# A change to a kernel

A Trainium2 kernel in raw Bass. Each change is traced through the code before it is run; then its result is given, and at the end why.

## The inputs

From the reference program:

~~~python
D_MODEL = 1024
BATCH = 1
SEQ = 1024
DEPTH = 1
CHUNK = 64
Q_BLOCK = 128
PLE_DIM = 256
DEEPNORM_ALPHA = (2 * DEPTH) ** 0.25
DEEPNORM_BETA = (8 * DEPTH) ** -0.25
LN_EPS = 1e-5
RMS_EPS = 1e-6
MIX_WIDTH = D_MODEL
HEAD_DIM = 64
POOL_WIDTH = MIX_WIDTH // 4
POOL_GROUPS = 4
POOL_GROUP_DIM = POOL_WIDTH // POOL_GROUPS
POOL_WINDOWS = (2, 4, 8, 16)
SSD_WIDTH = 3 * MIX_WIDTH // 8
SSD_HEADS = SSD_WIDTH // HEAD_DIM
SSD_GROUPS = 2
SSD_STATE = 128
SSD_CONV = 4
SSD_XBC_WIDTH = SSD_WIDTH + 2 * SSD_GROUPS * SSD_STATE
SB_WIDTH = MIX_WIDTH - POOL_WIDTH - SSD_WIDTH
SB_HEADS = SB_WIDTH // HEAD_DIM
COL_POOL = 0
COL_Z = COL_POOL + POOL_WIDTH
COL_XBC = COL_Z + SSD_WIDTH
COL_DT = COL_XBC + SSD_XBC_WIDTH
COL_Q = COL_DT + SSD_HEADS
COL_K = COL_Q + SB_WIDTH
COL_V = COL_K + SB_WIDTH
IN_COLS = COL_V + SB_WIDTH
D_FF = ((8 * D_MODEL // 3 + 255) // 256) * 256
FFN_CONV = 3
kernel_name = 'hybrid_pool_ssd_stickbreak_deepnorm_trunk'
_drawn_inputs = setup_inputs
def setup_inputs(seed: int = 0) -> dict:
    key = jax.random.key(seed)
    ks = jax.random.split(key, 26)
    def nrm(k, shape, scale):
        return jax.random.normal(k, shape, jnp.float32) * scale
    dt0 = jnp.exp(jax.random.uniform(ks[6], (DEPTH, SSD_HEADS), jnp.float32, np.log(1e-3), np.log(1e-1)))
    return {
        'x': nrm(ks[0], (BATCH, SEQ, D_MODEL), 1.0),
        'p': nrm(ks[1], (DEPTH, BATCH, SEQ, PLE_DIM), 1.0),
        'w_in': nrm(ks[2], (DEPTH, D_MODEL, IN_COLS), D_MODEL ** -0.5),
        'pool_w': nrm(ks[3], (DEPTH, POOL_GROUPS, POOL_GROUP_DIM, POOL_GROUP_DIM), POOL_GROUP_DIM ** -0.5),
        'pool_scale': 1.0 + nrm(ks[4], (DEPTH, POOL_WIDTH), 0.1),
        'ssd_conv_w': nrm(ks[5], (DEPTH, SSD_CONV, SSD_XBC_WIDTH), SSD_CONV ** -0.5),
        'ssd_conv_b': nrm(ks[7], (DEPTH, SSD_XBC_WIDTH), 0.01),
        'ssd_dt_bias': dt0 + jnp.log(-jnp.expm1(-dt0)),
        'ssd_a_log': jnp.log(jax.random.uniform(ks[8], (DEPTH, SSD_HEADS), jnp.float32, 1.0, 16.0)),
        'ssd_d': 1.0 + nrm(ks[9], (DEPTH, SSD_HEADS), 0.1),
        'ssd_norm_w': 1.0 + nrm(ks[10], (DEPTH, SSD_WIDTH), 0.05),
        'w_out': nrm(ks[11], (DEPTH, MIX_WIDTH, D_MODEL), MIX_WIDTH ** -0.5 * DEEPNORM_BETA),
        'ln1_g': 1.0 + nrm(ks[12], (DEPTH, D_MODEL), 0.05),
        'ln1_b': nrm(ks[13], (DEPTH, D_MODEL), 0.01),
        'ffn_w_up': nrm(ks[14], (DEPTH, D_MODEL, 2 * D_FF), D_MODEL ** -0.5),
        'ffn_conv_w': nrm(ks[15], (DEPTH, FFN_CONV, 2 * D_FF), FFN_CONV ** -0.5),
        'ffn_conv_b': nrm(ks[16], (DEPTH, 2 * D_FF), 0.01),
        'ffn_w_down': nrm(ks[17], (DEPTH, D_FF, D_MODEL), D_FF ** -0.5 * DEEPNORM_BETA),
        'ln2_g': 1.0 + nrm(ks[18], (DEPTH, D_MODEL), 0.05),
        'ln2_b': nrm(ks[19], (DEPTH, D_MODEL), 0.01),
        'ple_w_gate': nrm(ks[20], (DEPTH, D_MODEL, D_MODEL), D_MODEL ** -0.5),
        'ple_w_proj': nrm(ks[21], (DEPTH, PLE_DIM, D_MODEL), PLE_DIM ** -0.5 * DEEPNORM_BETA),
    }
def setup_inputs(seed=0):
    import zlib
    import numpy as np
    out = dict(_drawn_inputs(seed))
    spreads = {}
    factors = {'pool_scale': 2.836,
     'ssd_conv_b': 8.0,
     'ssd_d': 2.94,
     'ssd_norm_w': 3.986,
     'ln1_b': 5.434,
     'ffn_conv_b': 8.0,
     'ln2_b': 5.693}
    for name, (base, spread) in spreads.items():
        noise = np.random.default_rng([zlib.crc32(name.encode()), seed]).standard_normal(out[name].shape)
        drawn = base * np.exp(spread * noise) if base else spread * noise
        out[name] = __import__('jax').numpy.asarray(drawn.astype(out[name].dtype))
    for name, factor in factors.items():
        out[name] = (out[name] * factor).astype(out[name].dtype)
    return out
~~~

## The kernel

This version passes the check below. Parts that the changes do not touch are left out, as marked.

~~~python
from contextlib import ExitStack
import numpy as np
import concourse.bass as bass
from concourse import mybir
F32 = mybir.dt.float32
F32R = mybir.dt.float32r
I32 = mybir.dt.int32
SIGN = -2 ** 31
ALU = mybir.AluOpType
ACT = mybir.ActivationFunctionType
P = 128
D = 1024
S = 1024
HALF = 512
KT = D // P
MT = S // P
# ... lines 17 to 23 left out
FF_TILES = FF // P
PER_CHUNK = 2
CHUNKS = FF_TILES // PER_CHUNK
# ... lines 27 to 56 left out
RINGS = 3
RING_OF = {}
# ... lines 59 to 134 left out
for _s, _ps in enumerate(BY_STEP):
    for _it, _part, _parts in _ps:
        if _it[0] == "tile" and _it[2] == 0 and _part == 0:
            STARTS[IN_TILES.index(_it[1])] = _s
# ... lines 139 to 145 left out
for _name in H_TILES[:7]:
    CONV_AT.append(max([evacuated_at(("tile", _name)) + 1] + [t[-1] + GATE_LAG for t in TAPS_AT[-1:]]))
    TAPS_AT.append([s for s in range(CONV_AT[-1] + 1, NTICK) if s not in SPLIT_AT][:CONV - 1])
GATE_AT = [t[-1] + 1 for t in TAPS_AT]
for _name in H_TILES[7:10]:
# ... lines 151 to 157 stand in the diff
FULL = ([(o, 0) for o in OPERANDS] + [(d, 0) for d in (D0A, D1A, D0B, D1B)] + [(A22, 0)]
        + [(o, 1) for o in OPERANDS + (A22,)])
TAIL_OPS = ([(o, 0) for o in OPERANDS + (A22,)] + [(o, 1) for o in OPERANDS + (A22,)]
            + [(d, k) for k in range(2) for d in (D0A, D1A, D0B, D1B)])
PRODUCTS = {A11: 1, S1: 2, S2: 3, S3: 4, A12: 5, S4: 6, A22: 7}
LASTC = CHUNKS - 1
X_BANK, Y_BANK = (4, 2), (0, 6)
DOWN_BANKS, LAST_BANKS = (6, 7, 2, 3), (4, 5, 0, 1)
def ops(c):
    return TAIL_OPS if c == LASTC else FULL
def position(c, o, pp):
    return ops(c).index((o, pp))
def lo_count(c, o, pp):
    return len(FULL) * (c - 1) + position(c, o, pp) + 1
def product_count(c, o, pp):
    return 14 * (c - 1) + 7 * pp + PRODUCTS[o]
# ... lines 174 to 178 left out
TAIL = TASKS.index("rm0")
# ... lines 180 to 190 left out
def build(nc, ctx, a, out):
# ... lines 192 to 200 left out
    def sem(name):
        return ctx.enter_context(nc.semaphore(name))
# ... lines 203 to 212 left out
    st = put("ln_stats", [P, MT, 16])
# ... lines 214 to 224 left out
    def over(name, shape, first, dt=F32, of=0):
        assert first + (4 * int(np.prod(shape[1:])) + of * kb) / (4 * kb) <= 28, name
        return put(name, shape, dt, slot0 + (4 * first + of) * kb)
# ... lines 228 to 251 left out
    acc = over("acc", [P, KT, S], 0)
# ... lines 253 to 261 left out
    t1h, t1l = over("t1_hi", [P, 4, HALF], 21, F32R), over("t1_lo", [P, 4, HALF], 23, F32R)
    t2h, t2l = over("t2_hi", [P, 4, HALF], 11, F32R), over("t2_lo", [P, 4, HALF], 13, F32R)
    t4h, t4l = over("t4_hi", [P, 4, HALF], 15, F32R), over("t4_lo", [P, 4, HALF], 17, F32R)
    cf = over("conv_ff", [P, 2, S], 19)
    hh = [over("h_hi%d" % i, [P, S], (25, 26)[i], F32R) for i in range(2)]
# ... lines 267 to 272 stand in the diff
    lnb = over("ln2_bias", [P, D], 12)
    on = over("o_norm", [P, 4, D], 15)
    ps = ctx.enter_context(nc.psum_tensor("ps", [P, 8, HALF], F32))
    def two(i):
        return ps[:, 2 * i:2 * i + 2, :].rearrange("p b n -> p (b n)")
    def scores(hd):
        return two(1 + hd)
# ... lines 280 to 282 left out
    def table(name):
        return tab[:, TABLES.index(name), :]
# ... lines 285 to 320 left out
    y_norm, t_full, x1_done, x1_split = sem("y_norm"), sem("t_full"), sem("x1_done"), sem("x1_split")
    u_full, u_free, sig_done = sem("u_full"), sem("u_free"), sem("sig_done")
    t_made, t_hi, t_lo, n1_read = sem("t_made"), sem("t_hi"), sem("t_lo"), sem("n1_read")
    sum_done, op_hi_done, op_lo_done = sem("sum_done"), sem("op_hi_done"), sem("op_lo_done")
    prod_full, p1_done, combined = sem("prod_full"), sem("p1_done"), sem("combined")
# ... lines 326 to 335 stand in the diff
        eng.wait_ge(barrier, 4 * k)
    def wait_evacuated(eng, p):
        eng.wait_ge(p_free[p % 2], p // 2 + 1)
    def bank_of(p):
        return ps[:, p if p < 4 else p % 2, :]
    def unit_place(n, lo):
        kind, i = UNITS[n]
        if kind == "x":
            return (xl if lo else xh)[:, i, :]
        if kind == "out":
            return (ol if lo else oh)[i][:, :]
        if kind == "p":
            return (pl if lo else ph)[:, i, :]
        if kind == "proj":
            return (pwl if lo else pwh)[:, i, :]
        return (wl if lo else wh)[:, RING_OF[n] % RINGS, :]
# ... lines 352 to 369 left out
        nc.scalar.activation(unit_place(n, False), unit_raw(n), ACT.Copy).then_inc(hi_done, 1)
    def lo(n, eng=nc.vector):
        eng.wait_ge(hi_done, n + 1)
        eng.tensor_tensor(unit_place(n, True), unit_raw(n), unit_place(n, False).bitcast(F32),
                                ALU.subtract).then_inc(split_done, 1)
# ... lines 375 to 380 stand in the diff
        return {A11: raw[:, raw_a, 0:HALF], A12: raw[:, raw_a, HALF:D], A22: raw[:, raw_b, HALF:D],
                S1: t0[:, :], S3: t0[:, :], S2: t1, S4: t1,
                D0A: dn_raw[:, 0, :], D0B: dn_raw[:, 0, :], D1A: dn_raw[:, 1, :], D1B: dn_raw[:, 1, :]}[o]
    def wait_op_raw(eng, c, o, pp, it):
# ... lines 385 to 388 left out
            eng.wait_ge(raw_in[raw_b], 16 * (loads_before[raw_b] + pair + 1) + 32 * it)
        elif o in (S1, S2, S3, S4):
            eng.wait_ge(sum_done, 4 * pair + (S1, S2, S3, S4).index(o) + 1 + 8 * it)
        else:
# ... lines 393 to 398 stand in the diff
        b = c if q >= 0 else c - 1
        o_, pp_ = ops(b)[q]
        if o_ in PRODUCTS:
            eng.wait_ge(prod_full, product_count(b, o_, pp_) + 14 * it)
        else:
            eng.wait_ge(dn_full, 16 * (b - 1 + pp_) + (8 if o_ in (D0A, D1A) else 16) + 16 * it)
    def op_hi(c, o, pp, it=0):
        wait_op_raw(nc.scalar, c, o, pp, it)
        wait_op_place(nc.scalar, c, o, pp, it)
        nc.scalar.activation(op_place(c, o, pp, False), op_raw(o), ACT.Copy).then_inc(op_hi_done, 1)
    def op_lo(c, o, pp, it=0):
        nc.vector.wait_ge(op_hi_done, lo_count(c, o, pp) + 18 * it)
        nc.vector.tensor_tensor(op_place(c, o, pp, True), op_raw(o), op_place(c, o, pp, False).bitcast(F32),
                                ALU.subtract).then_inc(op_lo_done, 1)
    def up_row(pp, r):
        b = (Y_BANK if r else X_BANK)[pp]
        return ps[:, b:b + 2, :].rearrange("p b n -> p (b n)")
# ... lines 416 to 421 left out
    def _(eng):
# ... lines 423 to 451 left out
        def load_up(c, pp, r, it=0):
# ... lines 453 to 455 left out
        def load_down(c, o, it=0):
# ... lines 457 to 465 left out
        with eng.Fori(0, CHUNKS - 2) as it:
            eng.wait_ge(op_lo_done, lo_count(1, S4, 0) + 18 * it)
            load_up(1, 1, 0, it)
            eng.wait_ge(op_lo_done, lo_count(1, D1A, 0) + 18 * it)
            load_down(0, D0B, it)
            eng.wait_ge(op_lo_done, lo_count(1, D1B, 0) + 18 * it)
            load_down(1, D0A, it)
            eng.wait_ge(op_lo_done, lo_count(1, A22, 0) + 18 * it)
            load_up(1, 1, 1, it)
            eng.wait_ge(op_lo_done, lo_count(1, S4, 1) + 18 * it)
            load_up(2, 0, 0, it)
            eng.wait_ge(op_lo_done, lo_count(1, A22, 1) + 18 * it)
            load_up(2, 0, 1, it)
        eng.wait_ge(op_lo_done, lo_count(LASTC, S4, 0))
        load_up(LASTC, 1, 0)
        eng.wait_ge(op_lo_done, lo_count(LASTC, A22, 0))
        load_up(LASTC, 1, 1)
        eng.wait_ge(prod_full, product_count(LASTC, S2, 1))
        eng.dma_start(lng[:, :], a["ln2_g"].partition_broadcast(P)).then_inc(ln_in, 16)
        eng.dma_start(lnb[:, :], a["ln2_b"].partition_broadcast(P)).then_inc(ln_in, 16)
        eng.wait_ge(op_lo_done, lo_count(LASTC, D1A, 0))
        load_down(LASTC - 1, D0B)
        eng.wait_ge(op_lo_done, lo_count(LASTC, D1B, 0))
        load_down(LASTC, D0A)
# ... lines 490 to 499 stand in the diff
    @block.tensor
    def _(eng):
        mm = nc.tensor.matmul
        def three(dst, w_hi, w_lo, x_hi, x_lo, first, last):
            mm(dst, w_hi, x_hi, start=first, stop=False)
            mm(dst, w_hi, x_lo, start=False, stop=False)
            return mm(dst, w_lo, x_hi, start=False, stop=last)
        def piece(it, part, parts):
            kind, name, h, p = it
            bank = bank_of(p)
            if part == 0 and p >= 4:
                wait_evacuated(eng, p - 2 if p >= 6 else p - 4)
            if kind == "tile":
                i = IN_TILES.index(name)
# ... lines 514 to 517 left out
                for kt in range(part * KT // parts, (part + 1) * KT // parts):
                    c = slice(kt * P, (kt + 1) * P)
                    s_ = slice(h * HALF, (h + 1) * HALF)
                    if name == "dt":
                        mm(bank, wh[:, slot, c], xh[:, kt, s_], start=kt == 0, stop=False)
                        last = mm(bank, wh[:, slot, c], xl[:, kt, s_], start=False, stop=kt == KT - 1)
# ... lines 524 to 539 left out
        def z_scores(n):
# ... lines 541 to 547 left out
            s_, qc = g % 2, slice(b * P, (b + 1) * P)
# ... lines 549 to 576 left out
        def values(i):
            _, _, g, k, kb = BANK_TASKS[i]
            eng.wait_ge(wt_out, i + 1)
            first = kb == 2 * k + 1
# ... lines 581 to 585 left out
            for hd in range(2):
                c = slice(2 * hd * P + (P if first else 0), (2 * hd + 2) * P)
                last = mm(ps[:, 7, c], vn[g % 2][:, kb, :], un[:, c], start=first and hd == 0, stop=True,
                          skip_group_check=True)
            last.then_inc(av_done, 1)
        for kt in range(KT):
            eng.wait_ge(split_done, UNIT[("x", kt)] + 1)
            c = slice(kt * P, (kt + 1) * P)
            for kind, name, h, p in PROLOGUE[:4]:
                s_ = slice(h * HALF, (h + 1) * HALF)
# ... lines 596 to 600 left out
        for it in PROLOGUE[4:]:
# ... lines 602 to 628 left out
        def out_rows(m, kts):
# ... lines 630 to 634 left out
            for kt in kts:
# ... lines 636 to 638 left out
                elif kt < 5:
                    eng.wait_ge(ssd_split, (3, 2, 4).index(kt) + 1)
# ... lines 641 to 645 left out
        for name in TASKS:
# ... lines 647 to 671 left out
            dst = bank_pair(name)
# ... lines 673 to 703 left out
            elif kind == "po":
                for h in range(2):
                    s_ = slice(h * HALF, (h + 1) * HALF)
                    last = mm(dst[:, s_], pool_w[:, i, :], ht[:, 10 + i, s_], start=True, stop=True)
            elif kind == "rm":
                for j in range(3):
# ... lines 710 to 712 left out
                    for h in range(2):
                        s_ = slice(h * HALF, (h + 1) * HALF)
                        last = mm(dst[:, s_], table("rms_%d" % j), cv[:, 3 + j, s_], start=j == 0, stop=j == 2)
            elif kind == "sp":
                for h in range(2):
                    s_ = slice(h * HALF, (h + 1) * HALF)
# ... lines 719 to 728 left out
        def back(m):
# ... lines 730 to 732 left out
            dst = two(2 + m % 2)
# ... lines 734 to 741 left out
        def column_tile(dst, slot, n, halves):
            eng.wait_ge(split_done, n + 1)
            for h in halves:
                s_ = slice(h * HALF, (h + 1) * HALF)
# ... lines 746 to 755 left out
        def proj_item(j):
            dst = two(ple_item("proj", j) % 2)
            c = slice(j * P, (j + 1) * P)
            for h in range(2):
                s_ = slice(h * HALF, (h + 1) * HALF)
# ... lines 761 to 784 left out
        def first_up(t):
            n = FFN0 + t
            dst, slot = up_row(t // 2, t % 2), RING_OF[n] % RINGS
# ... lines 788 to 791 left out
            elif t == 3:
                column_tile(dst, slot, n, (1,)).then_inc(n1_read, 1)
            column_tile(dst, slot, n, (0,) if t == 3 else (0, 1)).then_inc(u_full, 1)
        def product(c, o, pp, it=0):
            first, second = slice(0, HALF), slice(HALF, S)
            x, y = X_BANK[pp], Y_BANK[pp]
            bank, t_h, t_l = {
                A11: (x, mh[:, 0:4, first], ml[:, 0:4, first]), S1: (x + 1, t1h, t1l), S2: (y + 1, t2h, t2l),
                S3: (y, mh[:, 0:4, second], ml[:, 0:4, second]), A12: (x, mh[:, 4:8, first], ml[:, 4:8, first]),
                S4: (x + 1, mh[:, 4:8, second], ml[:, 4:8, second]), A22: (y, t4h, t4l)}[o]
            w_h, w_l = op_place(c, o, pp, False), op_place(c, o, pp, True)
            fresh = o in (A11, S1, S2, S3)
            eng.wait_ge(op_lo_done, lo_count(c, o, pp) + 18 * it)
            for kt in range(4):
                k = slice(kt * P, (kt + 1) * P)
                dst = ps[:, bank, :]
                mm(dst, w_h[:, k], t_h[:, kt, :], start=fresh and kt == 0, stop=False, skip_group_check=True)
# ... lines 809 to 831 stand in the diff
            product(c, S1, 0, it)
            eng.wait_ge(row_done, 4 * (c - 1) + 2 + 4 * it)
            if c == 1:
                eng.wait_ge(t_lo, 12)
            product(c, S2, 0, it)
# ... lines 837 to 843 left out
        def even_last(c, it=0):
            eng.wait_ge(combined, 10 * (c - 1) + 3 + 10 * it)
            product(c, A22, 0, it)
        def odd(c, it=0):
            if c == LASTC:
                eng.wait_ge(row_done, 4 * (c - 1) + 3)
            else:
                eng.wait_ge(dn_added, 16 * (c - 1) + 15 + 16 * it)
            product(c, A11, 1, it)
            if c < LASTC:
                eng.wait_ge(dn_added, 16 * (c - 1) + 16 + 16 * it)
            product(c, S1, 1, it)
            if c == LASTC:
                eng.wait_ge(row_done, 4 * (c - 1) + 4)
            product(c, S2, 1, it)
# ... lines 859 to 862 left out
            product(c, S4, 1, it)
            eng.wait_ge(combined, 10 * (c - 1) + 8 + 10 * it)
            product(c, A22, 1, it)
        def chunk(c, it=0):
            even(c, it)
# ... lines 868 to 879 stand in the diff
                eng.wait_ge(o_nrm, m - 1)
            for kt in range(KT):
                last = turn(two((1, 3)[m % 2])[:, kt * P:(kt + 1) * P], acc[:, kt, m * P:(m + 1) * P])
            last.then_inc(o_full, 1)
        for t in range(4):
            first_up(t)
        chunk(1)
        with eng.Fori(0, CHUNKS - 4) as it:
            chunk(2, it)
        chunk(LASTC - 1)
        even(LASTC)
# ... lines 891 to 903 stand in the diff
        act = nc.scalar.activation
        def evacuate(it):
            kind, name, h, p = it
            if kind == "sums":
                return
            eng.wait_ge(p_full, p + 1)
            bank = bank_of(p)
            s_ = slice(h * HALF, (h + 1) * HALF)
            if kind == "turn":
                dst = dtt[:, s_] if name == 3 else vn[0][:, 4 * h:4 * h + 4, :].rearrange("p m n -> p (m n)")
                act(dst, bank, ACT.Copy).then_inc(p_free[p % 2], 1)
            elif name in H_TILES:
# ... lines 916 to 919 left out
                act(ht[:, H_TILES.index(name), s_], bank, ACT.Copy).then_inc(p_free[p % 2], 1)
            elif name in TURNED:
                g = TURNED.index(name)
                if name == "v2":
                    eng.wait_ge(av_done, TASKS_A_PAIR)
                dst = dtt if name == "dt" else vt[g % 2]
                act(dst[:, s_], bank, ACT.Copy).then_inc(p_free[p % 2], 1)
            else:
                g = int(name[1])
                act((qh if name[0] == "q" else kh)[g % 2][:, s_], bank, ACT.Copy).then_inc(qkv_hi, 1)
# ... lines 930 to 934 left out
        for it in PROLOGUE[:4]:
# ... lines 936 to 938 left out
        for it in PROLOGUE[4:]:
# ... lines 940 to 948 left out
        def outputs(g, k):
# ... lines 950 to 952 left out
            act(sb[HEAD:P, g, q], ps[HEAD:P, 7, 2 * P:4 * P], ACT.Copy).then_inc(o_out, 1)
        for n in range(NTICK + LAG):
# ... lines 955 to 960 left out
            if n in TASK_AT:
# ... lines 962 to 964 left out
                act(pair(un[:, :]), pair(ps[:, 6, :]), ACT.Copy).then_inc(wt_out, 1)
# ... lines 966 to 1006 left out
        def task(name):
            eng.wait_ge(d_full, TASKS.index(name) + 1)
# ... lines 1009 to 1017 left out
        def exponents(h):
            eng.wait_ge(arg_done, h + 1)
            if h >= 4:
                eng.wait_ge(d_full, TASKS.index("yy0") + 1)
            elif h >= 2:
                eng.wait_ge(sb_split, 3)
                eng.wait_ge(d_full, TASKS.index("st3") + 1)
# ... lines 1025 to 1042 left out
        eng.wait_ge(d_full, TASKS.index("yy1") + 1)
# ... lines 1044 to 1068 left out
        for m in range(MT):
# ... lines 1070 to 1072 left out
            act(st[:, m, 15:16], st[:, m, 14:15], ACT.Sqrt).then_inc(v_sqrt, 1)
# ... lines 1074 to 1082 left out
        for j in range(KT):
# ... lines 1084 to 1087 left out
            act(sig[:, j % 2, :], two(item % 2), ACT.Sigmoid).then_inc(sig_done, 1)
# ... lines 1089 to 1094 left out
        def tap(c, pp, r, it=0):
# ... lines 1096 to 1100 left out
            if 2 * c + pp:
                eng.wait_ge(h_done, 2 * c + pp + 2 * it)
# ... lines 1103 to 1105 left out
        def silu(c, pp, it=0):
            eng.wait_ge(row_done, 4 * c + 2 * pp + 1 + 4 * it)
            act(cf[:, 0, :], cf[:, 0, :], ACT.Silu).then_inc(silu_ff, 1)
        def h_high(c, pp, it=0):
            eng.wait_ge(glu_done, 2 * c + pp + 1 + 2 * it)
            if 0 < c < LASTC:
                eng.wait_ge(dn_full, 16 * c + 16 * it)
            elif c == LASTC:
                eng.wait_ge(prod_full, product_count(c, S1, 1))
            act((h2h if c == LASTC else hh)[pp][:, :], cf[:, 0, :], ACT.Copy).then_inc(hh_done, 1)
        def p1_copy(c, pp, it=0):
            eng.wait_ge(prod_full, product_count(c, A11, pp) + 14 * it)
# ... lines 1118 to 1121 left out
            act(pu[:, 0, :], ps[:, X_BANK[pp], :], ACT.Copy).then_inc(p1_done, 1)
# ... lines 1123 to 1147 left out
        def chunk(c, it=0):
# ... lines 1149 to 1179 left out
        with eng.Fori(0, CHUNKS - 4) as it:
            chunk(2, it)
        chunk(LASTC - 1)
        c = LASTC
# ... lines 1184 to 1187 left out
        op_hi(c, S2, 1)
# ... lines 1189 to 1195 left out
        h_high(c, 0)
        op_hi(c, D0A, 0)
        op_hi(c, D1A, 0)
        tap(c, 1, 0)
        op_hi(c, D0B, 0)
        op_hi(c, D1B, 0)
        silu(c, 1)
# ... lines 1203 to 1214 stand in the diff
            act(on[:, m % 4, :], two((1, 3)[m % 2]), ACT.Identity, scale=st[:, m, 13:14],
                bias=st[:, m, 12:13]).then_inc(o_nrm, 1)
    @block.vector
    def _(eng):
        v = nc.vector
        chained = [0]
        def link(ins):
            chained[0] += 1
            ins.then_inc(dve_chain, 1)
            eng.wait_ge(dve_chain, chained[0])
        def evacuate(it):
            kind, name, h, p = it
            if kind == "sums":
                eng.wait_ge(p_full, p + 1)
                v.tensor_copy(sm[:, 6:8, :], ps[:, p % 2, 0:128].rearrange("p (k n) -> p k n", k=2)[:, :, 0:DTN]
                              ).then_inc(p_free[p % 2], 1)
                wait_evacuated(eng, p)
                v.tensor_tensor(sm[:, 8, :], sm[:, 7, :], sm[:, 6, :], ALU.subtract).then_inc(decay_done, 1)
            elif kind == "turn" and name == 3:
                wait_evacuated(eng, p)
                f = slice(4 * h * SSD_HEADS, 4 * (h + 1) * SSD_HEADS)
# ... lines 1236 to 1241 left out
            elif kind == "tile" and name[0] in "qk":
                g, s_ = int(name[1]), slice(h * HALF, (h + 1) * HALF)
                eng.wait_ge(qkv_hi, HI_ORDER.index((kind, name, h)) + 1)
                hi_, lo_ = (qh, ql) if name[0] == "q" else (kh, kl)
                v.tensor_tensor(lo_[g % 2][:, s_], bank_of(p), hi_[g % 2][:, s_].bitcast(F32),
                                ALU.subtract).then_inc(p_free[p % 2], 1)
# ... lines 1248 to 1258 left out
        for it in PROLOGUE[:4]:
# ... lines 1260 to 1262 left out
        for it in PROLOGUE[4:]:
            evacuate(it)
        def remains(n, hd):
# ... lines 1266 to 1272 left out
            v.tensor_tensor(w, w, z[:, 1:keys], ALU.mult).then_inc(w_done, 1)
        for n in range(NTICK + LAG):
# ... lines 1275 to 1294 left out
            for j, at in enumerate(TAPS_AT):
                if n in at:
# ... lines 1297 to 1299 left out
                    ins = v.scalar_tensor_tensor(out=cv[:, j, b:], in0=ht[:, j, :S - b],
# ... lines 1301 to 1309 left out
            if n == DT_AT + 2:
# ... lines 1311 to 1313 left out
                v.scalar_tensor_tensor(out=sm[:, 5, :], in0=sm[:, 3, :], scalar=-1.0, in1=sm[:, 4, :],
                                       op0=ALU.mult, op1=ALU.mult).then_inc(dt_v, 1)
        meet(eng, 1)
        def task(name):
            eng.wait_ge(d_full, TASKS.index(name) + 1)
# ... lines 1319 to 1324 left out
        for k in range(4):
            src, free = task("xt%d" % k)
            for c in range(2):
                ch = 2 * k + c
                ins = v.tensor_tensor(heads(xdt[:, ch, :]), heads(src[:, c * HALF:c * HALF + SSD_W]),
                                      per_head(3, ch), ALU.mult)
                (ins.then_inc(free, 1) if c else ins.then_inc(xdt_done, 1))
        def argument(h):
# ... lines 1333 to 1335 left out
            for c in range(MT):
                t = slice(c * P, (c + 1) * P)
                ins = v.scalar_tensor_tensor(out=tmp[:, t], in0=src[:, t],
# ... lines 1339 to 1341 left out
        def decayed(h):
# ... lines 1343 to 1347 left out
            v.tensor_tensor(c_, c_, cv[:, 5 + g, :], ALU.mult).then_inc(wt_done, 1)
        def gated(i):
            src, free = task("yy%d" % i)
            eng.wait_ge(silu_done, 10)
            v.scalar_tensor_tensor(out=cv[:, i, :], in0=cv[:, i, :], scalar=param("ssd_d", i), in1=src,
                                   op0=ALU.mult, op1=ALU.add).then_inc(free, 1)
            evacuated("yy%d" % i)
            v.tensor_tensor(cv[:, i, :], cv[:, i, :], ht[:, 7 + i, :], ALU.mult).then_inc(hg_done, 1)
        for g in range(PAIRS):
            v.tensor_copy(mh[:, 5 + g, :], sb[:, g, :]).then_inc(mixh, 1)
        for k in range(4):
            src, free = task("st%d" % k)
            for c in range(2 if k < 3 else 1):
# ... lines 1361 to 1364 left out
                ins = v.tensor_tensor(hs[:, ch + 1, :], hs[:, ch + 1, :], src[:, c * HALF:c * HALF + SSD_W], ALU.add)
# ... lines 1366 to 1384 left out
        for k in range(2):
            src, free = task("po%d" % k)
            eng.wait_ge(mixh, 4 + k)
            v.scalar_tensor_tensor(out=ml[:, k, :], in0=src, scalar=param("pool_scale", k),
                                   in1=mh[:, k, :].bitcast(F32), op0=ALU.mult, op1=ALU.subtract).then_inc(free, 1)
# ... lines 1390 to 1392 left out
        def normalised(k):
            i = (1, 0, 2)[k]
            src = task("sp%d" % i)[0] if k else tmp[:, :]
            v.scalar_tensor_tensor(out=cv[:, i, :], in0=cv[:, i, :], scalar=param("norm_w", i), in1=src,
                                   op0=ALU.mult, op1=ALU.mult).then_inc(nrm_done, 1)
        def mix_lo(k):
            i = (1, 0, 2)[k]
            eng.wait_ge(mixh, 6 + k)
            v.tensor_tensor(ml[:, 2 + i, :], cv[:, i, :], mh[:, 2 + i, :].bitcast(F32),
                            ALU.subtract).then_inc(ssd_split, 1)
        lo(UNIT[("out", 0)])
        src, free = task("rm0")
        v.tensor_scalar(tmp[:, :], src, 1.0 / (SSD_W // 2), RMS_EPS, ALU.mult, ALU.add).then_inc(var_done, 1)
        lo(UNIT[("out", 1)])
        eng.wait_ge(sqrt_done, 1)
        for h in range(2):
            s_ = slice(h * HALF, (h + 1) * HALF)
            v.reciprocal(tmp[:, s_], tmp[:, s_]).then_inc(rms_done, 1)
# ... lines 1411 to 1421 left out
        def statistics(m, rows):
            v.bn_stats(st[:, m, 0:6], rows[:, 0:HALF])
            link(v.bn_stats(st[:, m, 6:12], rows[:, HALF:D]))
            link(v.bn_aggr(st[:, m, 12:14], st[:, m, 0:12]))
            return v.tensor_scalar(st[:, m, 14:15], st[:, m, 13:14], LN_EPS, None, ALU.add)
        def split_x1(m):
# ... lines 1428 to 1430 left out
            v.tensor_tensor(ml[:, :, t], acc[:, :, t], mh[:, :, t].bitcast(F32), ALU.subtract).then_inc(x1_split, 1)
        for m in range(MT):
# ... lines 1433 to 1438 left out
            v.scalar_tensor_tensor(out=yn[:, m % 2, :], in0=xn[:, :], scalar=ALPHA, in1=two(m % 2),
                                   op0=ALU.mult, op1=ALU.add).then_inc(y_read, 1)
            eng.wait_ge(y_read, m + 1)
            statistics(m, yn[:, m % 2, :]).then_inc(v_eps, 1)
# ... lines 1443 to 1446 left out
            v.tensor_scalar(yn[:, m % 2, :], yn[:, m % 2, :], st[:, m, 12:13], st[:, m, 15:16], ALU.subtract,
                            ALU.mult).then_inc(y_norm, 1)
# ... lines 1449 to 1456 left out
        for j in range(KT):
            item = ple_item("proj", j)
            eng.wait_ge(sig_done, j + 1)
            if j < 4:
                eng.wait_ge(t_hi, j + 1)
                v.tensor_tensor(t1l[:, j, :], t0[:, :], t1h[:, j, :].bitcast(F32), ALU.subtract).then_inc(t_lo, 1)
            eng.wait_ge(u_full, item + 1)
            v.tensor_tensor(sig[:, j % 2, :], sig[:, j % 2, :], two(item % 2), ALU.mult).then_inc(u_free, 1)
            eng.wait_ge(u_free, 2 * j + 1)
            eng.wait_ge(t_made, 4 * min(j + 1, 4))
            v.scalar_tensor_tensor(out=acc[:, j, :], in0=acc[:, j, :], scalar=ALPHA, in1=sig[:, j % 2, :],
                                   op0=ALU.mult, op1=ALU.add).then_inc(u_free, 1)
# ... lines 1469 to 1471 left out
        def taps(c, pp, r, it=0):
            t = 2 * pp + r
            src = up_row(pp, r)
            w = PARAMS["ff_w"] + 3 * (4 * c + t)
            eng.wait_ge(row_tap, 4 * c + t + 1 + 4 * it)
            v.scalar_tensor_tensor(out=cf[:, r, 1:], in0=src[:, :S - 1], scalar=column(w + 1, 12, it),
                                   in1=cf[:, r, 1:], op0=ALU.mult, op1=ALU.add).then_inc(row_mid, 1)
            eng.wait_ge(row_mid, 4 * c + t + 1 + 4 * it)
            v.scalar_tensor_tensor(out=cf[:, r, 2:], in0=src[:, :S - 2], scalar=column(w, 12, it),
                                   in1=cf[:, r, 2:], op0=ALU.mult, op1=ALU.add).then_inc(row_done, 1)
        def glu(c, pp, it=0):
            eng.wait_ge(silu_ff, 2 * c + pp + 1 + 2 * it)
            eng.wait_ge(row_done, 4 * c + 2 * pp + 2 + 4 * it)
            v.tensor_tensor(cf[:, 0, :], cf[:, 0, :], cf[:, 1, :], ALU.mult).then_inc(glu_done, 1)
        def h_low(c, pp, it=0):
            eng.wait_ge(hh_done, 2 * c + pp + 1 + 2 * it)
            h_h, h_l = (h2h, h2l) if c == LASTC else (hh, hl)
            v.tensor_tensor(h_l[pp][:, :], cf[:, 0, :], h_h[pp][:, :].bitcast(F32), ALU.subtract).then_inc(h_done, 1)
        def combine(c, pp, step, it=0):
# ... lines 1491 to 1493 left out
            product = {1: S2, 2: S1, 3: S3, 4: S4, 5: A22}[step]
            eng.wait_ge(prod_full, product_count(c, product, pp) + 14 * it)
            if step == 1:
                eng.wait_ge(p1_done, 2 * (c - 1) + pp + 1 + 2 * it)
                ins = v.tensor_tensor(u2, p1, ps[:, y + 1, :], ALU.add)
            elif step == 2:
                eng.wait_ge(combined, n + 1 + 10 * it)
                ins = v.tensor_tensor(p1, u2, ps[:, x + 1, :], ALU.add)
            elif step == 3:
                eng.wait_ge(combined, n + 2 + 10 * it)
                ins = v.tensor_tensor(ps[:, y + 1, :], p1, ps[:, y, :], ALU.add)
            elif step == 4:
                ins = v.tensor_tensor(ps[:, x + 1, :], u2, ps[:, x + 1, :], ALU.add)
# ... lines 1507 to 1524 stand in the diff
            eng.wait_ge(t_hi, 10 + 2 * i)
            v.tensor_tensor(t4l[:, 2 * i:2 * i + 2, :], sum_4[i][:, :, :], t4h[:, 2 * i:2 * i + 2, :].bitcast(F32),
                            ALU.subtract).then_inc(t_lo, 2)
        taps(0, 0, 0)
        lo(FFN0 + 3)
        taps(0, 0, 1)
        glu(0, 0)
        h_low(0, 0)
        taps(0, 1, 0)
# ... lines 1534 to 1536 left out
        v.tensor_tensor(ml[:, 0:4, HALF:S], sum_t[1][:, :, :], mh[:, 0:4, HALF:S].bitcast(F32),
                        ALU.subtract).then_inc(t_lo, 4)
        taps(0, 1, 1)
        op_lo(1, S2, 0)
# ... lines 1541 to 1544 left out
        op_lo(1, D0A, 0)
        op_lo(1, D1A, 0)
        h_low(0, 1)
        def chunk(c, it=0):
            combine(c, 0, 1, it)
            combine(c, 0, 2, it)
            op_lo(c, D0B, 0, it)
            combine(c, 0, 3, it)
            op_lo(c, D1B, 0, it)
# ... lines 1554 to 1565 stand in the diff
            op_lo(c, S4, 1, it)
            taps(c, 0, 1, it)
            op_lo(c, A22, 1, it)
            glu(c, 0, it)
            h_low(c, 0, it)
# ... lines 1571 to 1575 left out
            op_lo(c + 1, S2, 0, it)
# ... lines 1577 to 1579 left out
            taps(c, 1, 0, it)
            combine(c, 1, 5, it)
            op_lo(c + 1, S4, 0, it)
            taps(c, 1, 1, it)
            if c + 1 < LASTC:
                op_lo(c + 1, D0A, 0, it)
            glu(c, 1, it)
            if c + 1 < LASTC:
                op_lo(c + 1, D1A, 0, it)
# ... lines 1589 to 1601 left out
        taps(c, 0, 0)
        op_lo(c, S2, 1)
# ... lines 1604 to 1606 left out
        taps(c, 0, 1)
# ... lines 1608 to 1612 left out
        h_low(c, 0)
        op_lo(c, D0A, 0)
        combine(c, 1, 3)
        op_lo(c, D1A, 0)
        combine(c, 1, 4)
        taps(c, 1, 0)
# ... lines 1619 to 1656 stand in the diff
        chained = [0]
        def link(ins):
            chained[0] += 1
            ins.then_inc(pool_chain, 1)
            eng.wait_ge(pool_chain, chained[0])
        def doubled(dst, src, k, rows, done=None):
            link(g.tensor_copy(dst[rows, :k], src[rows, :k]))
            ins = g.tensor_tensor(dst[rows, k:], src[rows, k:], src[rows, :S - k], ALU.add)
            if done is None:
                link(ins)
            else:
                ins.then_inc(done, 1)
        for j in range(10):
            eng.wait_ge(gate_done, j + 1)
            x = cv[:, j, :] if j < 7 else ht[:, j, :]
            g.tensor_tensor(x, x, ht[:, min(j, 6), :], ALU.mult).then_inc(silu_done, 1)
# ... lines 1673 to 1676 left out
        for ch in range(MT):
# ... lines 1678 to 1682 left out
            g.tensor_tensor(heads(xw[:, ch, :]), heads(xdt[:, ch, :]), per_head(8, ch),
                            ALU.mult).then_inc(xw_done, 1)
        every, upper = slice(0, P), slice(HEAD, P)
        def mean_and_rest(i):
            eng.wait_ge(pool_scaled, i + 1)
            link(g.tensor_tensor(pb[:, 0:16], pb[:, 0:16], table("pool_cnt")[:, 16 * i:16 * i + 16], ALU.mult))
            g.tensor_tensor(ht[:, 10 + i, :], pb[:, :], ht[:, 10 + i, :], ALU.subtract).then_inc(pooled, 1)
# ... lines 1690 to 1693 left out
        for k in range(PAIRS):
            eng.wait_ge(mixh, k + 1)
            g.tensor_tensor(ml[:, 5 + k, :], sb[:, k, :], mh[:, 5 + k, :].bitcast(F32),
                            ALU.subtract).then_inc(sb_split, 1)
# ... lines 1698 to 1707 left out
        for j in range(4):
            if j:
                eng.wait_ge(t_lo, j)
            g.tensor_tensor(t0[:, :], acc[:, j, hi_half], acc[:, j, lo_half], ALU.subtract).then_inc(t_made, 1)
            eng.wait_ge(t_made, 4 * j + 1)
            g.tensor_tensor(sum_t[0][:, j, :], acc[:, 4 + j, hi_half], t0[:, :], ALU.subtract).then_inc(t_made, 1)
            g.tensor_tensor(sum_t[1][:, j, :], acc[:, 4 + j, hi_half], acc[:, j, hi_half],
                            ALU.subtract).then_inc(t_made, 1)
            eng.wait_ge(t_made, 4 * j + 3)
            g.tensor_tensor(sum_4[j // 2][:, j % 2, :], acc[:, 4 + j, lo_half], sum_t[0][:, j, :],
                            ALU.subtract).then_inc(t_made, 1)
        def weight_sums(c, pp, it=0):
# ... lines 1720 to 1723 left out
            if n:
                eng.wait_ge(op_lo_done, lo_count(c if pp else c - 1, S3, 1 - pp) + 18 * it)
            g.tensor_tensor(t0[:, :], wb[:, 0:HALF], wb[:, HALF:D], ALU.add).then_inc(sum_done, 1)
            if n:
                eng.wait_ge(op_lo_done, lo_count(c if pp else c - 1, S4, 1 - pp) + 18 * it)
            eng.wait_ge(sum_done, n + 1 + 8 * it)
            g.tensor_tensor(t1, t0[:, :], wa[:, 0:HALF], ALU.subtract).then_inc(sum_done, 1)
            eng.wait_ge(op_lo_done, lo_count(c, S1, pp) + 18 * it)
            eng.wait_ge(sum_done, n + 2 + 8 * it)
            g.tensor_tensor(t0[:, :], wa[:, 0:HALF], wb[:, 0:HALF], ALU.subtract).then_inc(sum_done, 1)
            eng.wait_ge(op_lo_done, lo_count(c, S2, pp) + 18 * it)
            g.tensor_tensor(t1, wa[:, HALF:D], t1, ALU.subtract).then_inc(sum_done, 1)
        for pp in range(2):
            weight_sums(1, pp)
        with eng.Fori(0, CHUNKS - 3) as it:
            for pp in range(2):
                weight_sums(2, pp, it)
# ... lines 1741 to 1752 stand in the diff
    return w.reshape(KT, P, n, P).transpose(2, 1, 0, 3).reshape(n, P, D)
def _tables():
    i, j = np.arange(P)[:, None], np.arange(P)[None, :]
    one = lambda c: np.broadcast_to(c, (P, P)).astype(np.float32)
    cnt = np.ones((P, P), np.float32)
# ... lines 1758 to 1814 left out
~~~

## The check

Each version is built for the chip and then run in the instruction-level simulator with its race detector on. The run must end, and the outputs must be finite and agree with the reference within bounds. A version can fail by a data race, a semaphore race, a deadlock, NaN or inf, wrong values, a read of memory that it has not written, or a refusal by the build. The simulator fills memory that was never written with NaN and refuses most reads of bytes that still belong to an earlier tile.

## Change 1, to the kernel above

~~~diff
--- before.py
+++ after.py
@@ -151,7 +151,7 @@
     GATE_AT.append(max(evacuated_at(("tile", _name)) + 1, GATE_AT[-1] + 2))
 DT_AT = evacuated_at(("turn", 3)) + 1
 SUMS_AT = 2 + next(s for s, d in enumerate(DONE_AT) if any(it[0] == "sums" for it in d))
-GAIN_ON_VECTOR = (3, 5, 6, 7)
+QUARTER = 2 * P
 A11, S1, S2, S3, A12, S4, A22 = "a11", "s1", "s2", "s3", "a12", "s4", "a22"
 OPERANDS = (A11, S1, S2, S3, A12, S4)
 D0A, D1A, D0B, D1B = "d0a", "d1a", "d0b", "d1b"
@@ -267,6 +267,8 @@
     hl = [over("h_lo%d" % i, [P, S], (27, 10)[i], F32R) for i in range(2)]
     h2h = [over("last_h_hi%d" % i, [P, S], (21, 23)[i], F32R) for i in range(2)]
     h2l = [over("last_h_lo%d" % i, [P, S], (22, 24)[i], F32R) for i in range(2)]
+    last_h = over("last_w_hi", [P, 2, HALF], 13, F32R)
+    last_l = over("last_w_lo", [P, 2, HALF], 14, F32R)
     pu = over("partial", [P, 2, HALF], 8)
     dn_raw = over("down_raw", [P, 2, HALF], 9)
     lng = over("ln2_gain", [P, D], 11)
@@ -326,10 +328,9 @@
     row_tap, row_mid, row_done = sem("row_tap"), sem("row_mid"), sem("row_done")
     silu_ff, glu_done, hh_done, h_done = sem("silu_ff"), sem("glu_done"), sem("hh_done"), sem("h_done")
     dn_in, dn_full, dn_added = sem("dn_in"), sem("dn_full"), sem("dn_added")
-    ln_in, o_full, o_eps, o_sqrt, o_aff, o_nrm, o_gain, o_bias = (
-        sem("ln_in"), sem("o_full"), sem("o_eps"), sem("o_sqrt"), sem("o_aff"), sem("o_nrm"), sem("o_gain"),
-        sem("o_bias"))
-    o_last = sem("o_last")
+    ln_in, o_full, o_eps, o_sqrt, o_aff, o_nrm, o_bias = (
+        sem("ln_in"), sem("o_full"), sem("o_eps"), sem("o_sqrt"), sem("o_aff"), sem("o_nrm"), sem("o_bias"))
+    o_cent, o_last = sem("o_cent"), sem("o_last")
     stored = [sem("stored%d" % i) for i in range(4)]
     def meet(eng, k):
         eng.drain().then_inc(barrier, 1)
@@ -375,6 +376,8 @@
     raw_a, raw_b = (FFN0 + 4) % RAWS, (FFN0 + 5) % RAWS
     loads_before = [sum(1 for n, u in enumerate(UNITS) if u[0] != "x" and n % RAWS == r) for r in range(RAWS)]
     def op_place(c, o, pp, lo):
+        if c == LASTC and pp and o in (D0B, D1B):
+            return (last_l if lo else last_h)[:, (D0B, D1B).index(o), :]
         s_ = (position(c, o, pp) + 4) % 6
         return (wl if lo else wh)[:, s_ // 2, s_ % 2 * HALF:(s_ % 2 + 1) * HALF]
     def op_raw(o):
@@ -393,6 +396,9 @@
             eng.wait_ge(dn_in, 64 * (c - 1 + pp) + (32 if o in (D0A, D1A) else 64) + 64 * it)
     def wait_op_place(eng, c, o, pp, it):
         q = position(c, o, pp) - 6
+        if c == LASTC and pp and o in (D0B, D1B):
+            eng.wait_ge(prod_full, product_count(c, S2, 1))
+            return
         if c == 1 and q < 0:
             eng.wait_ge(u_full, 2 * KT + {0: 3, 1: 3, 2: 4, 3: 4, 4: 2, 5: 2}[q + 6])
             return
@@ -490,10 +496,10 @@
         eng.wait_ge(op_lo_done, lo_count(LASTC, D1A, 1))
         load_down(LASTC, D0B)
         for m in range(MT):
-            if m < MT - 1:
+            if m < MT - 2:
                 eng.wait_ge(o_bias, m + 1)
             else:
-                eng.wait_ge(o_last, 1)
+                eng.wait_ge(o_last, m - MT + 3)
             eng.dma_start(out[m * P:(m + 1) * P, :], on[:, m % 4, :]).then_inc(stored[m % 4], 16)
         for i in range(4):
             eng.wait_ge(stored[i], 16 * MT // 4)
@@ -809,23 +815,34 @@
                 mm(dst, w_h[:, k], t_l[:, kt, :], start=False, stop=False, skip_group_check=True)
                 last = mm(dst, w_l[:, k], t_h[:, kt, :], start=False, stop=kt == 3, skip_group_check=True)
             last.then_inc(prod_full, 1)
-        def down(c, k, pp, it=0):
-            j, h = (k // 2, k % 2) if pp == 0 else (k % 8, k // 8)
+        def down(c, k, it=0):
+            j, h = k // 2, k % 2
             s_, jc = slice(h * HALF, (h + 1) * HALF), slice(j % 4 * P, (j % 4 + 1) * P)
             if k == 0:
-                eng.wait_ge(h_done, 2 * (c + pp) + 2 * it)
-            if (pp == 0 and k % 8 == 0) or (pp == 1 and k in (0, 4)):
-                eng.wait_ge(op_lo_done, lo_count(c, D1A if j < 4 else D1B, pp) + 18 * it)
-            first = 16 * (c - 1 + pp)
-            if k >= 4 or pp:
-                eng.wait_ge(dn_added, first + k - 3 + 16 * it)
-            bank = (LAST_BANKS if c == LASTC else DOWN_BANKS)[k % 4]
-            h_h, h_l = (h2h, h2l) if pp else (hh, hl)
+                eng.wait_ge(h_done, 2 * c + 2 * it)
+            if k % 8 == 0:
+                eng.wait_ge(op_lo_done, lo_count(c, D1A if j < 4 else D1B, 0) + 18 * it)
+            if k >= 4:
+                eng.wait_ge(dn_added, 16 * (c - 1) + k - 3 + 16 * it)
             for i in range(2):
                 o = ((D0A, D1A), (D0B, D1B))[j // 4][i]
-                last = three(ps[:, bank, :], op_place(c, o, pp, False)[:, jc], op_place(c, o, pp, True)[:, jc],
-                             h_h[i][:, s_], h_l[i][:, s_], i == 0, i == 1)
+                last = three(ps[:, DOWN_BANKS[k % 4], :], op_place(c, o, 0, False)[:, jc], op_place(c, o, 0, True)[:, jc],
+                             hh[i][:, s_], hl[i][:, s_], i == 0, i == 1)
             last.then_inc(dn_full, 1)
+        def last_down(q, jp, k):
+            pp, i = divmod(k, 2)
+            h_h, h_l = (h2h, h2l) if pp else (hh, hl)
+            s_ = slice(q * QUARTER, (q + 1) * QUARTER)
+            for j in (2 * jp, 2 * jp + 1):
+                o = ((D0A, D1A), (D0B, D1B))[j // 4][i]
+                w_h, w_l = op_place(LASTC, o, pp, False), op_place(LASTC, o, pp, True)
+                jc = slice(j % 4 * P, (j % 4 + 1) * P)
+                dst = ps[:, LAST_BANKS[jp], j % 2 * QUARTER:(j % 2 + 1) * QUARTER]
+                mm(dst, w_h[:, jc], h_h[i][:, s_], start=k == 0 and j % 2 == 0, stop=False, skip_group_check=True)
+                mm(dst, w_h[:, jc], h_l[i][:, s_], start=False, stop=False, skip_group_check=True)
+                last = mm(dst, w_l[:, jc], h_h[i][:, s_], start=False, stop=k == 3, skip_group_check=True)
+            if k == 3:
+                last.then_inc(dn_full, 1)
         def even(c, it=0):
             eng.wait_ge(row_done, 4 * (c - 1) + 1 + 4 * it)
             product(c, A11, 0, it)
@@ -868,12 +885,12 @@
             for k in range(16):
                 if k == 0:
                     eng.wait_ge(row_done, 4 * (c - 1) + 4 + 4 * it)
-                down(c, k, 0, it)
+                down(c, k, it)
             even_last(c, it)
             odd(c, it)
         def turn_back(m):
-            if m in (0, MT // 2):
-                eng.wait_ge(dn_added, 16 * (CHUNKS - 1) + 8 + 8 * (m // 4))
+            if m % 2 == 0:
+                eng.wait_ge(dn_added, 16 * (LASTC - 1) + 4 * (m // 2 + 1))
             if m == 0:
                 eng.wait_ge(row_done, 4 * CHUNKS)
             elif m >= 2:
@@ -891,13 +908,28 @@
         even_last(LASTC)
         odd(LASTC)
         eng.wait_ge(row_done, 4 * LASTC + 2)
-        for k in range(16):
-            down(LASTC, k, 0)
-        for k in range(16):
-            if k in (9, 10, 12, 13):
-                turn_back((9, 10, 12, 13).index(k))
-            down(LASTC, k, 1)
-        for m in range(MT // 2, MT):
+        eng.wait_ge(h_done, 2 * LASTC)
+        for jp in range(4):
+            if jp in (0, 2):
+                eng.wait_ge(op_lo_done, lo_count(LASTC, D1B if jp else D1A, 0))
+            last_down(0, jp, 0)
+            last_down(0, jp, 1)
+        eng.wait_ge(h_done, 2 * LASTC + 1)
+        for jp in range(4):
+            if jp in (0, 2):
+                eng.wait_ge(op_lo_done, lo_count(LASTC, D1B if jp else D1A, 1))
+            last_down(0, jp, 2)
+        eng.wait_ge(h_done, 2 * LASTC + 2)
+        for jp in range(4):
+            last_down(0, jp, 3)
+        for q in range(1, 4):
+            for jp in range(4):
+                eng.wait_ge(dn_added, 16 * (LASTC - 1) + 4 * (q - 1) + jp + 1)
+                for k in range(4):
+                    last_down(q, jp, k)
+                if jp in (0, 2):
+                    turn_back(2 * q - 2 + jp // 2)
+        for m in range(MT - 2, MT):
             turn_back(m)
     @block.scalar
     def _(eng):
@@ -1203,12 +1235,14 @@
         tap(c, 1, 1)
         op_hi(c, D0A, 1)
         op_hi(c, D1A, 1)
-        h_high(c, 1)
         op_hi(c, D0B, 1)
         op_hi(c, D1B, 1)
+        h_high(c, 1)
         for m in range(MT):
             eng.wait_ge(o_eps, m + 1)
             act(st[:, m, 15:16], st[:, m, 14:15], ACT.Sqrt).then_inc(o_sqrt, 1)
+            if m >= MT - 2:
+                continue
             eng.wait_ge(o_aff, m + 1)
             if m >= 4:
                 eng.wait_ge(stored[m % 4], 16 * (m // 4))
@@ -1507,18 +1541,26 @@
             else:
                 ins = v.tensor_tensor(ps[:, y, :], u2, ps[:, y, :], ALU.add)
             ins.then_inc(combined, 1)
-        def add_down(c, pp, ks, it=0):
-            first = 16 * (c - 1 + pp)
+        def add_down(c, ks, it=0):
+            first = 16 * (c - 1)
             for k in ks:
-                j, h = (k // 2, k % 2) if pp == 0 else (k % 8, k // 8)
+                j, h = k // 2, k % 2
                 eng.wait_ge(dn_full, first + k + 1 + 16 * it)
                 dst = acc[:, j, h * HALF:(h + 1) * HALF]
                 if k == 0:
                     eng.wait_ge(u_free, 2 * KT)
                     if first:
                         eng.wait_ge(dn_added, first + 16 * it)
-                bank = (LAST_BANKS if c == LASTC else DOWN_BANKS)[k % 4]
-                v.tensor_tensor(dst, dst, ps[:, bank, :], ALU.add).then_inc(dn_added, 1)
+                v.tensor_tensor(dst, dst, ps[:, DOWN_BANKS[k % 4], :], ALU.add).then_inc(dn_added, 1)
+        def add_last(q, jps):
+            for jp in jps:
+                n = 16 * (LASTC - 1) + 4 * q + jp
+                eng.wait_ge(dn_full, n + 1)
+                if q == 0 and jp == 0:
+                    eng.wait_ge(dn_added, n)
+                dst = acc[:, 2 * jp:2 * jp + 2, q * QUARTER:(q + 1) * QUARTER]
+                v.tensor_tensor(dst, dst, ps[:, LAST_BANKS[jp], :].rearrange("p (j n) -> p j n", j=2),
+                                ALU.add).then_inc(dn_added, 1)
         eng.wait_ge(t_hi, 8)
         v.tensor_tensor(t2l[:, :, :], sum_t[0][:, :, :], t2h[:, :, :].bitcast(F32), ALU.subtract).then_inc(t_lo, 4)
         for i in range(2):
@@ -1554,12 +1596,12 @@
             op_lo(c, A22, 0, it)
             combine(c, 0, 4, it)
             taps(c, 0, 0, it)
-            add_down(c, 0, range(5), it)
+            add_down(c, range(5), it)
             op_lo(c, A11, 1, it)
-            add_down(c, 0, range(5, 8), it)
+            add_down(c, range(5, 8), it)
             op_lo(c, S1, 1, it)
             op_lo(c, S2, 1, it)
-            add_down(c, 0, range(8, 16), it)
+            add_down(c, range(8, 16), it)
             op_lo(c, S3, 1, it)
             op_lo(c, A12, 1, it)
             combine(c, 0, 5, it)
@@ -1619,38 +1661,46 @@
         op_lo(c, D0B, 0)
         op_lo(c, D1B, 0)
         combine(c, 1, 5)
-        add_down(c, 0, range(0, 2))
-        taps(c, 1, 1)
         op_lo(c, D0A, 1)
         op_lo(c, D1A, 1)
-        add_down(c, 0, range(2, 6))
+        taps(c, 1, 1)
         glu(c, 1)
-        add_down(c, 0, range(6, 9))
-        h_low(c, 1)
-        add_down(c, 0, range(9, 11))
         op_lo(c, D0B, 1)
         op_lo(c, D1B, 1)
-        add_down(c, 0, range(11, 16))
-        add_down(c, 1, range(9))
+        h_low(c, 1)
+        add_last(0, range(4))
         eng.wait_ge(ln_in, 32)
-        def gain(m):
-            eng.wait_ge(o_nrm, m + 1)
-            v.tensor_tensor(on[:, m % 4, :], on[:, m % 4, :], lng[:, :], ALU.mult).then_inc(o_gain, 1)
-        for m in range(MT):
-            eng.wait_ge(o_full, m + 1)
-            statistics(m, two((1, 3)[m % 2])).then_inc(o_eps, 1)
-            if m < 4:
-                add_down(c, 1, ((9,), (10, 11), (12, 13), (14, 15))[m])
-            if m - 1 in GAIN_ON_VECTOR:
-                gain(m - 1)
+        def rows(m):
+            return two((1, 3)[m % 2])
+        def affine(m):
             eng.wait_ge(o_sqrt, m + 1)
             link(v.reciprocal(st[:, m, 13:14], st[:, m, 15:16]))
-            v.scalar_tensor_tensor(out=st[:, m, 12:13], in0=st[:, m, 12:13], scalar=-1.0, in1=st[:, m, 13:14],
-                                   op0=ALU.mult, op1=ALU.mult).then_inc(o_aff, 1)
-        m = MT - 1
-        gain(m)
-        eng.wait_ge(o_gain, len(GAIN_ON_VECTOR))
-        v.tensor_tensor(on[:, m % 4, :], on[:, m % 4, :], lnb[:, :], ALU.add).then_inc(o_last, 1)
+            v.tensor_scalar(st[:, m, 12:13], st[:, m, 12:13], st[:, m, 13:14], -1.0, ALU.mult,
+                            ALU.mult).then_inc(o_aff, 1)
+        for q in range(1, 4):
+            m = 2 * q - 2
+            add_last(q, (0,))
+            eng.wait_ge(o_full, m + 1)
+            statistics(m, rows(m)).then_inc(o_eps, 1)
+            add_last(q, (1,))
+            affine(m)
+            add_last(q, (2,))
+            eng.wait_ge(o_full, m + 2)
+            statistics(m + 1, rows(m + 1)).then_inc(o_eps, 1)
+            add_last(q, (3,))
+            affine(m + 1)
+        for m in range(MT - 2, MT):
+            eng.wait_ge(o_full, m + 1)
+            statistics(m, rows(m)).then_inc(o_eps, 1)
+            eng.wait_ge(stored[m % 4], 16)
+            y = on[:, m % 4, :]
+            v.scalar_tensor_tensor(out=y, in0=rows(m), scalar=st[:, m, 12:13], in1=lng[:, :], op0=ALU.subtract,
+                                   op1=ALU.mult).then_inc(o_cent, 1)
+            eng.wait_ge(o_sqrt, m + 1)
+            link(v.reciprocal(st[:, m, 13:14], st[:, m, 15:16]))
+            eng.wait_ge(o_cent, m - MT + 3)
+            v.scalar_tensor_tensor(out=y, in0=y, scalar=st[:, m, 13:14], in1=lnb[:, :], op0=ALU.mult,
+                                   op1=ALU.add).then_inc(o_last, 1)
     @block.gpsimd
     def _(eng):
         g = nc.gpsimd
@@ -1741,12 +1791,9 @@
         for pp in range(2):
             weight_sums(LASTC, pp)
         eng.wait_ge(ln_in, 32)
-        for m in range(MT - 1):
-            if m in GAIN_ON_VECTOR:
-                eng.wait_ge(o_gain, GAIN_ON_VECTOR.index(m) + 1)
-            else:
-                eng.wait_ge(o_nrm, m + 1)
-                link(g.tensor_tensor(on[:, m % 4, :], on[:, m % 4, :], lng[:, :], ALU.mult))
+        for m in range(MT - 2):
+            eng.wait_ge(o_nrm, m + 1)
+            link(g.tensor_tensor(on[:, m % 4, :], on[:, m % 4, :], lng[:, :], ALU.mult))
             g.tensor_tensor(on[:, m % 4, :], on[:, m % 4, :], lnb[:, :], ALU.add).then_inc(o_bias, 1)
 def _tiles(w):
     n = w.shape[1] // P
~~~

### Trace

1. Hunks in order.
 - `GAIN_ON_VECTOR` goes, `QUARTER` = 256 comes.
 - `last_h`, `last_l`: [P,2,512] F32R at slots 13 and 14.
 - `o_gain` goes, `o_cent` comes.
 - `op_place` and `wait_op_place` send (LASTC, D0B/D1B, 1) to the new buffers behind `prod_full`.
 - Sync waits on `o_last` for m = 6, 7.
 - PE: `down` loses pp; new `last_down` works by quarters in banks 4, 5, 0, 1; `turn_back` has new waits; the tail is reordered.
 - Scalar: `h_high(c, 1)` moves after the last `op_hi`; m = 6, 7 get only the square root.
 - Vector: new `add_last`, reordered tail, `affine`, fused final two rows.
 - Pool: m = 0..5 only, always taking the gain.

2. Space and slots. [P,2,512] fp32 is 4 KiB, one slot each: 13 and 14. `t2l` at 13 holds 8 KiB, so it covers exactly these two. `lng` is 11, `lnb` 12 and `on` 15-18, so nothing late overlaps them in the printed lines. The last read of `t2l` is product (10, S2, 1). Scalar waits `prod_full >= product_count(c, S2, 1)`, incremented by that product's last matmul. The Trainium skill (TensorE page) states that matmuls complete in program order. Vector's low half waits `op_hi_done`, behind the same event. Some late `over` lines are left out; a buffer live during the chunks could not have shared a slot with `t2l`.

3. Weight places. In TAIL_OPS, D0A0..D1B0 are positions 14..17, giving places 0, 1, 2, 3. D0A1 and D1A1 are 18 and 19, giving 4 and 5. D0B1 and D1B1 would have reused 0 and 1, still read by quarters 1 to 3; the new buffers avoid that. D0A1 waits for q = 12 = (S4,1) and D1A1 for q = 13 = (A22,1), the former holders of places 4 and 5. No later tail operand overwrites 0..5.

4. Can the new scalar/vector order hang? Scalar: `tap(c,1,1)`, D0A1, D1A1, D0B1, D1B1, `h_high`. Vector: `combine(c,1,5)`, low D0A1, low D1A1, `taps(c,1,1)`, `glu`, low D0B1, low D1B1, `h_low`. D0B1's raw load waits in sync for the low part of D1A1, which vector issues before taps, so it arrives. `h_high` needs `glu_done` 22, and `glu` needs `silu_ff` 22 and `row_done` 44, all issued earlier. High and low orders agree with positions, so the counts 18*9+position+1 hold. Vector waits on no `dn_full` before `h_low`, so PE cannot close a cycle here.

5. PE, quarter 0. `h_done >= 20` covers `hh`/`hl` of chunk 9; 21 and 22 cover `h2h[0]` and `h2h[1]` and their low halves. k = 0..3 gives (pp,i) = (0,0),(0,1),(1,0),(1,1), and the waits before k = 2 and k = 3 are 21 and 22. Weights: jp 0, 1 are the A pair, behind D1A; jp 2, 3 are the B pair, behind D1B, for each pp. Banks 4, 5, 0, 1 belonged to `up_row(0, *)`; `row_done >= 42` says both were consumed. Vector's `taps(c,1,1)` reads banks 6 and 7, which are disjoint.

6. Written-bits. Each bank holds two j blocks of 256 columns. `start=k == 0 and j % 2 == 0` is set once per bank and quarter, on the even j. Does the odd j add onto stale data? By the Trainium skill (PSUM page) a start clears bits over the whole bank for the written quadrants, so the odd block's first write overwrites and the rest add. The even block's later matmuls carry no start. For q = 1 the same start occurs again, after the previous sum was read.

7. Counts. `down` for c = 1..9 ends at `dn_full` = 144. The last part adds 4 per quarter, to 160. `add_last(0, 0)` waits `dn_full` 145 and `dn_added` 144, which orders it after the chunk 9 adds to `acc`. PE before q = 1, jp = 0 waits `dn_added` 145; q = 2, jp = 1 waits 150; q = 3, jp = 3 waits 156. Each is the add that emptied that very bank. Later adds touch other columns of `acc`, so they need no self wait. Both operands are [P,2,256], with only one in PSUM.

8. `turn_back`: m = 0 waits 148, m = 2 waits 152, m = 4 waits 156, m = 6 waits 160. Rows 2q and 2q+1 occupy columns 256q to 256q+255, so each wait covers its quarter. Banks are 2-3 and 6-7; m = 0 waits `row_done` 44. For m >= 2 the wait is `o_nrm >= m-1`, at most 6 for m = 7, and scalar gives six (m = 0..5). It covers scalar's read of m-2, and vector's statistics read lies before it through `o_aff`.

9. Interlock, first trip q = 1. PE does product (1,0) after `dn_added` 145, then turn 0 after 148; both exist after `add_last(0, range(4))`. Vector waits `dn_full` 149, adds, then `o_full` 1. It adds jp 1, and `affine(0)` gets `o_sqrt` 1. jp 2 precedes turn 1 on PE, and vector adds it before waiting `o_full` 2. Middle, q = 2: turn 2 needs 152 (all of q = 1 added) and `o_nrm` 1, after `affine(0)`; turn 3 needs `o_nrm` 2, after `affine(1)`. Last, q = 3: turn 4 needs `o_nrm` 3 and turn 5 needs 4, from `affine(2)` and `affine(3)` in q = 2. Turn 7 needs 6, from `affine(5)`, before vector waits `o_full` 7. No cycle appears. Scalar's m = 4 waits `stored[0]` 16, through Pool's `o_bias` 1 and sync, none of which waits for later work.

10. `affine`: mean * rstd * -1 equals the old bias. The pointer scalar comes first and an immediate second; the Vector page of the Trainium skill allows both kinds. The reciprocal is behind `link`. Its overwrite of column 13 comes after the epsilon op by `o_eps` then `o_sqrt`.

11. Final rows. m = 6 writes `on` slot 2, m = 7 slot 3, each behind `stored[m % 4] >= 16`, the store of m = 2 or 3. Scalar and Pool writes of those slots precede that store through `o_nrm` and `o_bias`. First op: (x - mean) * gain, with one PSUM and one SBUF input; the mean is linked by `bn_aggr`. `o_cent` waits are 1 and 2, so the second op sees the first's y, and rstd is linked. The result y*rstd + bias is the same formula. Could scalar lack the square root? It does it before `continue`, after `o_eps` 7 and 8. Sync waits `o_last` 1 and 2, and the final `stored` counts are 32 each.

12. Removed waits. `o_gain` had its uses in `gain`, in vector's wait before its last bias add and in Pool, all gone. Pool now links its gain before the bias for every m < 6, after `ln_in` 32. Vector waits `ln_in` 32 before reading `lng`. The printed callers of `add_down` and `down` all match the new signatures.

13. Weighing. No fault found. The riskiest new access is the write of `last_l` over `t2l`, closed by `prod_full >= product_count(c, S2, 1)`; next is the shared-bank accumulation, closed by the single start per bank. The remaining doubt lies in lines left out. The forecast is a pass.

Verdict before the run: it passes the check (chance of passing: 87 in 100).

### Result

The version passed the check. It also gave the right result on a Trainium2 chip.

## Why change 1 passed

A near version failed with a semaphore race:

~~~text
SemaphoreRace: DVE (I-8525) increments semaphore 194:o_nrm from 6 to 7 and is not ordered after PE (I-5589)'s wait for it >= 6, which can be met by Activation (I-6917) (incremented it to 6) and also by this update: on hardware the wait may pass after either.
~~~

From that version to this one:

~~~diff
--- before.py
+++ after.py
@@ -331,5 +331,5 @@
     ln_in, o_full, o_eps, o_sqrt, o_aff, o_nrm, o_bias = (
         sem("ln_in"), sem("o_full"), sem("o_eps"), sem("o_sqrt"), sem("o_aff"), sem("o_nrm"), sem("o_bias"))
-    o_last = sem("o_last")
+    o_cent, o_last = sem("o_cent"), sem("o_last")
     stored = [sem("stored%d" % i) for i in range(4)]
     def meet(eng, k):
@@ -1696,8 +1696,8 @@
             y = on[:, m % 4, :]
             v.scalar_tensor_tensor(out=y, in0=rows(m), scalar=st[:, m, 12:13], in1=lng[:, :], op0=ALU.subtract,
-                                   op1=ALU.mult).then_inc(o_nrm, 1)
+                                   op1=ALU.mult).then_inc(o_cent, 1)
             eng.wait_ge(o_sqrt, m + 1)
             link(v.reciprocal(st[:, m, 13:14], st[:, m, 15:16]))
-            eng.wait_ge(o_nrm, m + 1)
+            eng.wait_ge(o_cent, m - MT + 3)
             v.scalar_tensor_tensor(out=y, in0=y, scalar=st[:, m, 13:14], in1=lnb[:, :], op0=ALU.mult,
                                    op1=ALU.add).then_inc(o_last, 1)
~~~

The easiest place to break is the reuse of PSUM by the last `turn_back`. For m = 7 PE waits `o_nrm` >= 6 and then overwrites banks 6 and 7, which scalar's `act(on[:, m % 4, :], ...)` for m = 5 still reads. The wait is sound only if six increments mean six finished scalar rows. Scalar supplies exactly six, because `if m >= MT - 2: continue` stops at m = 5. Vector's new first pass over rows 6 and 7 signals through `.then_inc(o_cent, 1)`, so it cannot add to that count.

The near version put that increment on `o_nrm`. Vector's op for m = 6 needs `o_full` 7 and `stored[2]` 16, and neither implies scalar's row 5 or PE's wait. It could lift the count from 5 to 6 and let turn 7 begin early. The message names this: DVE (I-8525) is not ordered after PE (I-5589)'s wait for >= 6, which Activation (I-6917) was to meet. That the instructions are rows 6, 7 and 5 is likely, from the counts. The rule, that an increment which the wait did not count but which could also meet it in place of one that it counted must be ordered after the wait or after the increments that it counted, fits the message.

The other reuses hold too: each later quarter waits for the `dn_added` count that emptied its bank, and `last_h`/`last_l` wait for product (S2, 1). The chip result covers the passing version; the near version on a chip is not run.

The trace in hindsight. Steps 7 to 9 decided it, with the counts 145, 150, 156 for the banks, 148 to 160 for the turns and `o_nrm` up to 6. Step 8 says "scalar gives six" without asking whether vector also increments `o_nrm`, and step 11 counts `o_cent` as 1 and 2 without saying why a separate semaphore is needed; the near version's fault lies just there. Step 2 rested partly on left-out `over` lines, with an inference that no live buffer shares slots 13 and 14; the pass settles that doubt for this version.

To carry over. When a second engine takes over the last rows of a pipeline, check that its completion signal does not feed a semaphore whose count another engine still waits on to reuse a buffer, unless the wait counts that signal as well or it is ordered after that wait or after the increments that the wait counts, and that, where the wait is for the first engine's rows only, the first engine's increments alone reach that count.
